# A change to a kernel

A Trainium2 kernel in raw Bass. Each change is traced through the code before it is run; then its result is given, and at the end why.

## The inputs

From the reference program:

~~~python
D_MODEL = 1024
BATCH = 1
SEQ = 128
DEPTH = 1
DEC_BATCH = 1
DEC_SEQ = 512
PAST_LEN = 128
GRID_W = 64
GLA_HEADS = 4
GLA_DK = D_MODEL // 16
GLA_DV = D_MODEL // 8
GLA_WIDTH = GLA_HEADS * GLA_DV
GATE_RANK = 16
GATE_NORM = 16.0
CHUNK = 64
POOL_WINDOWS = (2, 4, 8, 16)
POOL_GROUPS = 4
POOL_WIDTH = D_MODEL // 2
POOL_GC = POOL_WIDTH // POOL_GROUPS
MIX_WIDTH = GLA_WIDTH + POOL_WIDTH
N_EXPERTS = 16
CAPACITY_FACTOR = 2
D_FF_EXPERT = ((8 * D_MODEL // 3 + 127) // 128) * 128
SPLITS = (GLA_HEADS * GLA_DK, GLA_HEADS * GLA_DK, GLA_WIDTH, GLA_WIDTH, GATE_RANK, GATE_RANK, POOL_WIDTH)
IN_COLS = sum(SPLITS)
EPS = 1e-6
kernel_name = "hybrid_gla_pool_ecmoe_diffusion_step"
_drawn_inputs = setup_inputs
def setup_inputs(seed: int = 0) -> dict:
    key = jax.random.key(seed)
    ks = jax.random.split(key, 24)
    f32 = jnp.float32
    D = D_MODEL
    nrm = lambda k, shape, s: jax.random.normal(k, shape, f32) * s
    st_shape = (DEC_BATCH, DEPTH, GLA_HEADS, GLA_DK, GLA_DV)
    return {
        "x_prompt": nrm(ks[0], (BATCH, SEQ, D), 1.0),
        "x_sample": nrm(ks[1], (DEC_BATCH, DEC_SEQ, D), 1.0),
        "state_gla_fwd": nrm(ks[2], st_shape, 1.0),
        "state_gla_bwd": nrm(ks[3], st_shape, 1.0),
        "c": nrm(ks[4], (DEC_BATCH, D), 1.0),
        "c_ctx": nrm(ks[5], (D,), 1.0),
        "norm_mix_g": 1.0 + nrm(ks[6], (DEPTH, D), 0.02),
        "w_ada": nrm(ks[7], (DEPTH, D, 6 * D), 0.5 * D ** -0.5),
        "b_ada": nrm(ks[8], (DEPTH, 6 * D), 0.02),
        "w_in": nrm(ks[9], (DEPTH, D, IN_COLS), D ** -0.5),
        "w_a_up_f": nrm(ks[10], (DEPTH, GATE_RANK, GLA_HEADS * GLA_DK), GATE_RANK ** -0.5),
        "b_a_f": nrm(ks[11], (DEPTH, GLA_HEADS * GLA_DK), 0.1),
        "w_a_up_b": nrm(ks[12], (DEPTH, GATE_RANK, GLA_HEADS * GLA_DK), GATE_RANK ** -0.5),
        "b_a_b": nrm(ks[13], (DEPTH, GLA_HEADS * GLA_DK), 0.1),
        "gla_norm_g": 1.0 + nrm(ks[14], (DEPTH, GLA_DV), 0.02),
        "w_pool": nrm(ks[15], (DEPTH, POOL_GROUPS, POOL_GC, POOL_GC), POOL_GC ** -0.5),
        "pool_scale": 1.0 + nrm(ks[16], (DEPTH, POOL_WIDTH), 0.1),
        "w_out": nrm(ks[17], (DEPTH, MIX_WIDTH, D), MIX_WIDTH ** -0.5),
        "norm_ffn_g": 1.0 + nrm(ks[18], (DEPTH, D), 0.02),
        "w_router": nrm(ks[19], (DEPTH, D, N_EXPERTS), D ** -0.5),
        "w_e_gate": nrm(ks[20], (DEPTH, N_EXPERTS, D, D_FF_EXPERT), D ** -0.5),
        "w_e_up": nrm(ks[21], (DEPTH, N_EXPERTS, D, D_FF_EXPERT), D ** -0.5),
        "w_e_down": nrm(ks[22], (DEPTH, N_EXPERTS, D_FF_EXPERT, D), D_FF_EXPERT ** -0.5),
        "final_norm_g": 1.0 + nrm(ks[23], (D,), 0.02),
    }
def setup_inputs(seed=0):
    import zlib
    import numpy as np
    out = dict(_drawn_inputs(seed))
    spreads = {}
    factors = {'state_gla_fwd': 8.0,
     'state_gla_bwd': 8.0,
     'gla_norm_g': 8.0,
     'norm_ffn_g': 8.0,
     'final_norm_g': 2.905}
    for name, (base, spread) in spreads.items():
        noise = np.random.default_rng([zlib.crc32(name.encode()), seed]).standard_normal(out[name].shape)
        drawn = base * np.exp(spread * noise) if base else spread * noise
        out[name] = __import__('jax').numpy.asarray(drawn.astype(out[name].dtype))
    for name, factor in factors.items():
        out[name] = (out[name] * factor).astype(out[name].dtype)
    return out
~~~

## The kernel

This version passes the check below. Parts that the changes do not touch are left out, as marked.

~~~python
from contextlib import ExitStack
import concourse.bass as bass
from concourse import mybir
F32 = mybir.dt.float32
F32R = mybir.dt.float32r
U32 = mybir.dt.uint32
ALU = mybir.AluOpType
ACT = mybir.ActivationFunctionType
AX_X = mybir.AxisListType.X
P = 128
D = 1024
KD = D // P
L_LAT, L_CTX = 512, 128
T_LAT = L_LAT // P
TILES = T_LAT + 1
NTOK = L_LAT + L_CTX
LAT, CTX = 0, 1
HEADS, DK, DV, CHUNK = 4, 64, 128, 64
# ... lines 19 to 22 left out
EXPERTS = 16
FF = 2816
CAP_LAT, CAP_CTX = 2 * L_LAT // EXPERTS, 2 * L_CTX // EXPERTS
SLOTS = CAP_LAT + CAP_CTX
# ... lines 27 to 31 left out
TOK, ROW_TILES = 32, 3
PHASES, GROUPS = 2, 4
PHASE = FF // PHASES
GCOLS = PHASE // GROUPS
CH, DC = D // P, PHASE // P
RING, EXP_UNIT = 12, 3 * D
EXP_UNITS = 24
# ... lines 39 to 84 left out
K_ID, K_TRIF, K_TRIB, K_POOL, K_COLS = 0, 128, 256, 384, 384 + 8 * 128
# ... lines 86 to 94 left out
def state_slot(t, c, direction, start):
    first = (0, 9)[direction] if t < T_LAT else (18, 21)[direction]
    n = (2 * t if t < T_LAT else 0) + c
    return first + (n + (direction == 1) if start else n + (direction == 0))
def build(nc, x_prompt, x_sample, state_fwd, state_bwd, c, c_ctx, norm_mix_g, w_ada, b_ada, w_in,
# ... lines 100 to 103 left out
    with ctx:
        base = (nc.sbuf_base + 63) // 64 * 64
        KB = 1024
        RAW = base
        HT = RAW + PRE_RING * UNIT * 4
# ... lines 109 to 111 left out
        EX = DR + 40 * KB
# ... lines 113 to 134 left out
        parts_of = keep("parts_of", [P, 2])
# ... lines 136 to 139 left out
        mtab = keep("mtab", [P, 4, CH])
# ... lines 141 to 145 left out
        modrow = keep("modrow", [P, 2, 512])
# ... lines 147 to 161 left out
        S = at("S", [P, 24, HP, DV], F32, ST)
# ... lines 163 to 188 left out
        xn2 = at("xn2", [P, TILES, D], F32, HT)
# ... lines 190 to 193 left out
        xg = at("xg", [P, ROW_TILES, 256], F32, L0)
        xe = at("xe", [P, ROW_TILES, CH, TOK], F32, L0 + 3 * KB)
# ... lines 196 to 204 left out
        pr = at("pr", [P, TILES, EXPERTS], F32, tk)
# ... lines 206 to 208 left out
        gi = at("gi", [EXPERTS, SLOTS], U32, tk + 704)
        gif = at("gif", [EXPERTS, SLOTS], F32, tk + 1024)
        idxG = at("idxG", [P, EXPERTS * 3], U32, tk + 1344)
# ... lines 212 to 217 left out
        qtab = at("qtab", [EXPERTS, 4], F32, tk + 1952)
        spare = at("spare", [EXPERTS, TOK - CAP_CTX], F32, tk + 1984)
        rowsG = at("rowsG", [EXPERTS, 3, P], F32, EX + K_COLS * 4)
        rowsS = at("rowsS", [EXPERTS, 2, P], F32, EX + K_COLS * 4 + 1536)
        rowsW = at("rowsW", [EXPERTS, 2, P], F32, EX + K_COLS * 4 + 2560)
# ... lines 223 to 228 left out
        ident = const[:, K_ID:K_ID + P]
# ... lines 230 to 233 left out
        psum = ctx.enter_context(nc.psum_tensor("bank", [P, 8, 512], F32))
        bank = [psum[:, n, :] for n in range(8)]
# ... lines 236 to 261 left out
        xn2_dram = nc.dram_tensor("xn2_dram", (NTOK, D), F32).ap()
        acc_dram = nc.dram_tensor("acc_dram", (NTOK + TOK - CAP_CTX, D), F32).ap()
        rows_dram = nc.dram_tensor("rows_dram", (3, 2, D), F32).ap()
        def sem(name):
            return ctx.enter_context(nc.semaphore(name))
        vec_in, id_in, const_in, pos_in, w0_in = map(sem, ("vec_in", "id_in", "const_in", "pos_in", "w0_in"))
        pos_set, pos_ps, x_row, ada_used, scaled, w0_h, w0_l = map(sem, ("pos_set", "pos_ps", "x_row", "ada_used", "scaled", "w0_h", "w0_l"))
        tile_in = [sem(f"tile_in{t}") for t in range(TILES)]
        small_in, up_in, state_in, xs_out, x_back, fin_in = map(sem, ("small_in", "up_in", "state_in", "xs_out", "x_back", "fin_in"))
        raw_full = [sem(f"raw_full{n}") for n in range(RING)]
        ring_full = raw_full
        xg_in = [sem(f"xg_in{t}") for t in range(ROW_TILES)]
        acc_out, xn2_out, scattered, out_done, mod_in, q_set = map(sem, (
            "acc_out", "xn2_out", "scattered", "out_done", "mod_in", "q_set"))
        hi_done, lo_done, unit_used = map(sem, ("hi_done", "lo_done", "unit_used"))
        act_step, dve_step, pool_step = map(sem, ("act_step", "dve_step", "pool_step"))
        cleared, pool_turn = sem("cleared"), sem("pool_turn")
        padded = sem("padded")
        vecT_ps, vecT_sb, cond_set, parts_set = map(sem, ("vecT_ps", "vecT_sb", "cond_set", "parts_set"))
        x_pos, x_sq, x_rt, x_norm = map(sem, ("x_pos", "x_sq", "x_rt", "x_norm"))
        xT_act, xT_dve = map(sem, ("xT_act", "xT_dve"))
        mod_row, mod_ps, mod_done, gate_ps, gate_out, gate_in, gatef_sb = map(sem, ("mod_row", "mod_ps", "mod_done", "gate_ps", "gate_out", "gate_in", "gatef_sb"))
        xT_ps, hl_done, hc_done, h_hi, h_lo = map(sem, ("xT_ps", "hl_done", "hc_done", "h_hi", "h_lo"))
        wza_h, wza_l, za_ps, za_sb = map(sem, ("wza_h", "wza_l", "za_ps", "za_sb"))
        la_ps, la_abs, la_exp, la_min, la_ln, la_done = map(sem, ("la_ps", "la_abs", "la_exp", "la_min", "la_ln", "la_done"))
        win_ps, evac_act, evac_dve = map(sem, ("win_ps", "evac_act", "evac_dve"))
        g_s1, g_exp, g_kst, g_attn, g_kstT, g_mask, g_kcopy, g_kv, g_kvs = map(sem, (
            "g_s1", "g_exp", "g_kst", "g_attn", "g_kstT", "g_mask", "g_kcopy", "g_kv", "g_kvs"))
        scan_done, o_ps, o_sq, o_rt, o_n = map(sem, ("scan_done", "o_ps", "o_sq", "o_rt", "o_n"))
        p_ps, p_sb, m_ps, m_hi, m_lo = map(sem, ("p_ps", "p_sb", "m_ps", "m_hi", "m_lo"))
        wo_ps, wo_ev, x2_sq, x2_rt, x2_n = map(sem, ("wo_ps", "wo_ev", "x2_sq", "x2_rt", "x2_n"))
        xt_ps, xt_act, xt_dve, lg_ps, wrt_set, brow_ps, brow_set = map(sem, (
            "xt_ps", "xt_act", "xt_dve", "lg_ps", "wrt_set", "brow_ps", "brow_set"))
        r_sub, r_exp, r_pr, r_prT = map(sem, ("r_sub", "r_exp", "r_pr", "r_prT"))
        ada_in = [sem(f"ada_in{q}") for q in range(4)]
        gate_bias, x2_rc = map(sem, ("gate_bias", "x2_rc"))
        primed = sem("primed")
        topk, idx_ps, idx_sb = map(sem, ("topk", "idx_ps", "idx_sb"))
# ... lines 300 to 305 stand in the diff
        def pre_source(n):
            kind, b, kh = PRE[n]
            if kind == "ada":
                w, c0 = w_ada[0], b * 512
            elif kind == "win":
                w, c0 = w_in[0], WIN_BLOCKS[b]
            else:
                w, c0 = w_out[0], b * 512
            return rows(w[kh * 512:(kh + 1) * 512, c0:c0 + 512])
        def expert_source(e, first, kind, ph, q):
            rows_ = slice(parts_in(kind, q)[0], parts_in(kind, q)[-1] + 1)
            cols = slice(ph * PHASE, (ph + 1) * PHASE)
            if kind == "down":
                return w_e_down[0, first:EXPERTS][e, cols, :].rearrange("(p c) n -> p c n", c=DC)[:, rows_, :]
            w = (w_e_up if kind == "up" else w_e_gate)[0, first:EXPERTS]
            return w[e, :, cols].rearrange("(p c) n -> p c n", c=CH)[:, rows_, :]
# ... lines 322 to 325 left out
        def ring_need(j, i):
            return 16 * (pre_loads(EXP_SLOTS[j % RING], NPRE) + j // RING + 1) + i * (16 * (EXP_UNITS // RING))
        def unit(j, i):
            return NSPLIT + j + i * EXP_UNITS
        def tile_rows(dram, s):
            lo, hi = (0, L_LAT) if s == LAT else (L_LAT, NTOK)
# ... lines 332 to 338 left out
        def _(sp):
            def load(dst, src, done):
                sp.dma_start(dst, src).then_inc(done, 16)
# ... lines 342 to 347 left out
            for n in range(NPRE):
                if n >= FRONT:
                    last = [q for q in range(n) if pre_slot(q) == pre_slot(n)]
                    if last and PRE[last[-1]][0] == "ada":
                        _, b, kh = PRE[last[-1]]
                        sp.wait_ge(ada_used, ada_count(b, kh))
                    elif last:
                        sp.wait_ge(lo_done, split_count(last[-1]))
                    elif pre_slot(n) in SPLIT_SLOTS:
                        sp.wait_ge(unit_used, split_count(split_user(pre_slot(n))))
                    else:
                        sp.wait_ge(w0_l, 1)
                load(pre_place(n).rearrange("p (k n) -> p k n", k=4), pre_source(n),
                     raw_full[pre_slot(n)])
                if n == WOUT0:
                    sp.wait_ge(g_s1, TILES)
                    for h in range(2):
                        sp.dma_start(gfab[64 * h:64 * h + 64, :], b_ada[0:1, 5 * D + 512 * h:5 * D + 512 * h + 512].broadcast_to([64, 512])).then_inc(gate_bias, 16)
                    for q in range(4):
                        sp.dma_start(gfc[32 * q:32 * q + 32, :], b_ada[0:1, 5 * D + 256 * q:5 * D + 256 * q + 256].broadcast_to([32, 256])).then_inc(gate_bias, 16)
                if n == FRONT - 1:
                    load(wza[:, :, :], rows(w_in[0, :, 1536:1568]), small_in)
                    load(wpool[:, :, :], w_pool[0].rearrange("g c d -> c g d"), small_in)
                    load(wrt[:, :, :], rows(w_router[0]), small_in)
                    load(const[:, P:K_COLS], consts[:, P:K_COLS], const_in)
            def expert_load(j, e, first):
                load(ring_unit(j), expert_source(e, first, *BODY[j]), ring_full[EXP_SLOTS[j % RING]])
            def fill(n):
                if n < 2:
                    sp.wait_ge(lo_done, split_count(max(pre_last(n), pre_last(n + 1))))
                elif n == 2:
                    sp.wait_ge(unit_used, NSPLIT)
                elif n == 8:
# ... lines 381 to 387 stand in the diff
                if j < RING:
                    fill(j)
                else:
                    sp.wait_ge(unit_used, unit(j - RING, 0) + 1)
                expert_load(j, 0, 0)
            with sp.Fori(0, EXPERTS - 1) as i:
                for j in range(EXP_UNITS):
                    sp.wait_ge(unit_used, unit(j - RING + EXP_UNITS, i) + 1)
                    expert_load(j, i, 1)
            sp.wait_ge(unit_used, unit(RING + 1, EXPERTS - 1) + 1)
            sp.wait_ge(scattered, 32 * (EXPERTS - 1))
            for t in range(TILES):
                load(acc_sb[:, t, :], acc_dram[t * P:(t + 1) * P, :], tile_in[t])
            sp.dma_start(fin_g[:, :], final_norm_g.unsqueeze(0).broadcast_to([P, D])).then_inc(fin_in, 16)
            for t in range(TILES):
                sp.wait_ge(f_done, t + 1)
                dst = y_sample[0, t * P:(t + 1) * P, :] if t < T_LAT else y_prompt[0]
                load(dst, acc_sb[:, t, :], out_done)
            sp.wait_ge(out_done, 16 * TILES)
        @block.gpsimd
        def _(pool):
            n = [0]
            def step(ins):
                n[0] += 1
                ins.then_inc(pool_step, 1)
                pool.wait_ge(pool_step, n[0])
# ... lines 414 to 420 left out
            step(nc.gpsimd.memset(wup[:, :], 0.0))
# ... lines 422 to 429 left out
            pool.dma_start(tile_rows(xs_dram, LAT), x_all[:, 0:T_LAT, :]).then_inc(xs_out, 16)
            pool.wait_ge(xs_out, 16)
            pool.wait_ge(la_done, TILES)
            for direction, st in ((0, state_fwd), (1, state_bwd)):
                t, ch = (0, 0) if direction == 0 else (T_LAT - 1, 1)
                slot = state_slot(t, ch, direction, True)
                for hp in range(HP):
                    pool.dma_start(S[:, slot, hp, :], st[0, 0, 2 * hp:2 * hp + 2].rearrange("a d v -> (a d) v")).then_inc(state_in, 16)
# ... lines 438 to 445 left out
            for a in range(3):
                for st in range(2):
                    pool.dma_start(rows_dram[a, st].rearrange("(k p) -> k p", p=P), mrows[2 * KD * a + st:2 * KD * a + 2 * KD:2, :]).then_inc(gate_out, 16)
            pool.wait_ge(gate_out, 96)
            for st in range(2):
                pool.dma_start(gate_a[:, st, :], rows_dram[0, st:st + 1, :].broadcast_to([P, D])).then_inc(gate_in, 16)
            pool.wait_ge(o_ps, TILES)
            pool.wait_ge(state_in, 16 * 8)
            pool.dma_start(x2[:, 0:T_LAT, :], tile_rows(xs_dram, LAT)).then_inc(x_back, 16)
            pool.dma_start(x2[:, T_LAT, :], x_prompt[0]).then_inc(x_back, 16)
            pool.dma_start(mtab[:, :, :], rows_dram[1:3].rearrange("a s (p c) -> p (a s) c", c=CH)).then_inc(mod_in, 16)
            pool.wait_ge(m_ps, HEADS + 1)
            for q in range(4):
                nc.gpsimd.memset(qtab[:, q:q + 1], float(q)).then_inc(q_set, 1)
            for s in range(TOK - CAP_CTX):
                nc.gpsimd.memset(spare[:, s:s + 1], float(4 * (NTOK + s))).then_inc(q_set, 1)
            for t in range(TILES):
                tok = slice(t * P, (t + 1) * P)
                pool.wait_ge(wo_ev, 2 * t + 2)
                pool.dma_start(acc_dram[tok, :], x2[:, t, :]).then_inc(acc_out, 16)
# ... lines 466 to 473 stand in the diff
                    in_offset=bass.IndirectOffsetOnAxis(ap=idx, axis=0)).then_inc(xg_in[t], 16)
# ... lines 475 to 484 stand in the diff
                step(nc.gpsimd.memset(iota[64 * h:64 * h + 64, 0, 0:1], float(h)))
            for q in range(4):
                step(nc.gpsimd.memset(iota[32 * q:32 * q + 32, 1, 0:1], float(q)))
            w = 1
            while w < P:
                for a in range(2):
                    step(nc.gpsimd.tensor_scalar(iota[:, a, w:2 * w], iota[:, a, 0:w], float(2 * w * (a + 1)), None, ALU.add))
                w *= 2
            for t in range(TILES):
                a = t // T_LAT
                nc.gpsimd.tensor_scalar(own[:, t, :], iota[:, a, :], float(t * P * 2 * (a + 1)), idx_f[:, a:a + 1], ALU.add, ALU.is_equal).then_inc(own_set, 1)
            steps0 = n[0]
            def rows_of(i):
                for t in range(ROW_TILES):
                    pool.wait_ge(xg_in[t], 16 * i + 16)
                pool.wait_ge(xe_t, 3 * i + 3)
                nc.gpsimd.tensor_copy(idx_g[:, :], idxG[:, bass.ds(3 * i + 3, 3)]).then_inc(pool_step, 1)
                pool.wait_ge(pool_step, 2 * i + steps0 + 1)
                pool.sem_inc(pool_turn, 1)
                for t in range(ROW_TILES):
# ... lines 505 to 508 left out
                pool.sem_inc(pool_turn, 1)
                for a, y in ((0, yab), (1, yc)):
                    nc.gpsimd.indirect_dma_start(
# ... lines 512 to 514 left out
                        compute_op=ALU.add).then_inc(scattered, 16)
                pool.wait_ge(scattered, 32 * i + 32)
                pool.sem_inc(y_free, 1)
            pool.wait_ge(acc_out, 16 * (TILES + 1))
            pool.sem_inc(y_free, 1)
# ... lines 520 to 522 left out
        def _(act):
# ... lines 524 to 527 left out
            def step(ins):
                n[0] += 1
                ins.then_inc(act_step, 1)
                act.wait_ge(act_step, n[0])
            def high(u):
                act.wait_ge(raw_full[pre_slot(u)], 16 * (pre_loads(pre_slot(u), u) + 1))
                if pre_split(u) < SPLIT:
                    if slot_user(u) is not None:
                        act.wait_ge(unit_used, split_count(slot_user(u)))
# ... lines 537 to 563 left out
            def mod_rows(b):
# ... lines 565 to 568 left out
                nc.scalar.copy(modrow[:, q % 2, :], ada_bank(b)[:, :]).then_inc(mod_row, 1)
# ... lines 570 to 599 left out
            for b in range(4):
# ... lines 601 to 613 left out
                for t in range(TILES) if b == 3 else range(0, TILES, 2):
                    if t < TILES - 1:
                        act.wait_ge(win_ps, (TILES - 1) * b + t + 1)
                    else:
                        act.wait_ge(unit_used, split_count(WIN0 + 2 * b + 1))
# ... lines 619 to 652 left out
            def mix_high(blocks, ctx_bank, done):
                for q, (m, b) in enumerate(blocks):
                    act.wait_ge(m_ps, done + q + 1)
                    nc.scalar.activation(mix[:, 0:T_LAT, 0, mix_at(m), :], bank[b][:, :].rearrange("p (t n) -> p t n", t=T_LAT),
                                         ACT.Copy, scale=mix_scale(m)).then_inc(m_hi, 1)
                act.wait_ge(m_ps, done + HEADS + 1)
# ... lines 659 to 692 left out
            def exps(t):
                act.wait_ge(r_sub, t + 1)
                nc.scalar.activation(pr[:, t, :], pr[:, t, :], ACT.Exp, accum_out=prs[:, t:t + 1]).then_inc(r_exp, 1)
# ... lines 696 to 706 left out
            nc.scalar.activation(xn2[:, T_LAT, :], x2[:, T_LAT, :], ACT.Copy, scale=rstd[:, T_LAT:TILES]).then_inc(x2_n, 1)
# ... lines 708 to 710 left out
            def silu(ph, i):
                act.wait_ge(unit_used, unit(8 * ph + 3, i) + 1)
                act.wait_ge(hid_done, 2 * i + ph + 1)
                nc.scalar.activation(sg[:, :, :], psum[:, 0:ROW_TILES, 0:GCOLS], ACT.Silu).then_inc(silu_done, 1)
            act.sem_inc(silu_done, 1)
# ... lines 716 to 730 left out
        def _(dve):
            n = [0]
            def step(ins):
                n[0] += 1
                ins.then_inc(dve_step, 1)
                dve.wait_ge(dve_step, n[0])
# ... lines 737 to 780 left out
            def modulated(k):
                for s, lo, hi, done in ((LAT, 0, L_LAT, hl_done), (CTX, L_LAT, NTOK, hc_done)):
                    nc.vector.tensor_scalar(hT[:, k, lo:hi], hT[:, k, lo:hi], scaleA[:, k, s:s + 1],
                                            modT[:, k, s:s + 1], ALU.mult, ALU.add).then_inc(done, 1)
# ... lines 785 to 852 left out
            def gla_decays(t):
# ... lines 854 to 869 left out
                for a in range(2):
                    ins = nc.vector.tensor_tensor(kss[:, a].rearrange("p h (c t) -> p (h c) t", c=2),
# ... lines 872 to 877 left out
            def scores(t):
# ... lines 879 to 884 left out
                for par in range(2):
                    ins = nc.vector.tensor_tensor(attn[:, t].rearrange("p (h q) t -> p h q t", q=2)[:, :, par], scratch[par][:, 0], scratch[par][:, 1], ALU.add)
# ... lines 887 to 892 left out
            def scan(t, ch, direction, signal=None):
                a, b = state_slot(t, ch, direction, True), state_slot(t, ch, direction, False)
                for hp in range(HP):
                    ins = nc.vector.scalar_tensor_tensor(out=S[:, b, hp, :], in0=S[:, a, hp, :], scalar=dec[:, t, direction, hp, ch:ch + 1],
# ... lines 897 to 921 left out
            nc.vector.scalar_tensor_tensor(out=scaleF[:, :, :], in0=modT[:, 32:40, :], scalar=1.0, in1=gf, op0=ALU.add, op1=ALU.mult).then_inc(mod_done, 1)
# ... lines 923 to 935 left out
            def mix_low(blocks, ctx_bank, done):
                for q, (m, b) in enumerate(blocks):
                    dve.wait_ge(m_hi, done + q + 1)
                    nc.vector.scalar_tensor_tensor(out=mix[:, 0:T_LAT, 1, mix_at(m), :], in0=bank[b][:, :].rearrange("p (t n) -> p t n", t=T_LAT),
                                                   scalar=mix_scale(m), in1=mix[:, 0:T_LAT, 0, mix_at(m), :], op0=ALU.mult, op1=ALU.subtract).then_inc(m_lo, 1)
                dve.wait_ge(m_hi, done + 2 * HEADS)
                for m, _ in blocks:
                    h = m % HEADS
                    nc.vector.scalar_tensor_tensor(out=mix[:, T_LAT, 1, mix_at(m), :], in0=bank[ctx_bank][:, h * P:(h + 1) * P],
                                                   scalar=mix_scale(m), in1=mix[:, T_LAT, 0, mix_at(m), :], op0=ALU.mult, op1=ALU.subtract).then_inc(m_lo, 1)
            def o_norm(tiles, pair):
# ... lines 947 to 949 left out
                for t in tiles:
# ... lines 951 to 954 left out
                    nc.vector.tensor_tensor(on[:, t], on[:, t], proj[:, t, 3, :].rearrange("p (h v) -> p h v", h=HEADS), ALU.mult).then_inc(o_n, 1)
# ... lines 956 to 963 left out
            for st in (LAT, CTX):
                nc.vector.tensor_tensor(wrtS[:, st], wrt[:, :, :], scaleF[:, :, st].unsqueeze(2).broadcast_to([P, KD, EXPERTS]), ALU.mult).then_inc(wrt_set, 1)
# ... lines 966 to 970 left out
            def residual(t, half):
# ... lines 972 to 974 left out
                else:
                    dve.wait_ge(unit_used, split_count(WOUT0 + 2 * half + 1))
                step(nc.vector.tensor_tensor(wtmp[:, :], bank[2 * (t % 2) + half][:, :], gate_a[:, CTX if t == T_LAT else LAT, cols], ALU.mult))
                nc.vector.tensor_tensor(x2[:, t, cols], x2[:, t, cols], wtmp[:, :], ALU.add).then_inc(wo_ev, 1)
                dve.wait_ge(wo_ev, 2 * t + half + 1)
            def norm2(t):
                dve.wait_ge(x2_rt, t + 1)
                step(nc.vector.reciprocal(rstd[:, t:t + 1], rstd[:, t:t + 1]))
                nc.vector.tensor_scalar(xn2[:, t, :], x2[:, t, :], rstd[:, t:t + 1], None, ALU.mult).then_inc(x2_n, 1)
# ... lines 984 to 988 left out
            def less_max(t):
                dve.wait_ge(lg_ps, t + 1)
                lg = bank[7][:, t * EXPERTS:(t + 1) * EXPERTS]
                step(nc.vector.reduce_max(prm[:, t:t + 1], lg, AX_X))
                nc.vector.tensor_scalar(pr[:, t, :], lg, prm[:, t:t + 1], None, ALU.subtract).then_inc(r_sub, 1)
            def share(t):
                dve.wait_ge(r_exp, t + 1)
                step(nc.vector.reciprocal(prs[:, t:t + 1], prs[:, t:t + 1]))
                nc.vector.tensor_scalar(pr[:, t, :], pr[:, t, :], prs[:, t:t + 1], None, ALU.mult).then_inc(r_pr, 1)
            def best(first, s, last):
                work = prT_l[:, :] if first == 0 else prT_c[:, :]
                step(nc.vector.max(gv[:, s:s + 8], work))
                step(nc.vector.max_index(gi[:, s:s + 8], gv[:, s:s + 8], work))
                if not last:
                    step(nc.vector.match_replace(work, gv[:, s:s + 8], work, -1.0))
# ... lines 1004 to 1007 left out
                residual(t, 0)
                turned_row(t - 1)
                residual(t, 1)
                norm2(t)
                less_max(t - 1)
            for t in range(T_LAT - 1):
                share(t)
            turned_row(T_LAT - 1)
            less_max(T_LAT - 1)
            share(T_LAT - 1)
# ... lines 1018 to 1024 stand in the diff
                    residual(T_LAT, 1)
                if r == 2:
                    dve.wait_ge(x2_rt, TILES)
                    nc.vector.reciprocal(rstd[:, T_LAT:TILES], rstd[:, T_LAT:TILES]).then_inc(x2_rc, 1)
                if r == 5:
# ... lines 1030 to 1049 stand in the diff
            for d in range(2):
                slot_rows(quarters(rowsG[:, 2, :])[:, :, CAP_CTX * d:CAP_CTX * d + CAP_CTX], gif[:, CAP_LAT:SLOTS], CAP_CTX, 4, 4.0, ALU.add).then_inc(topk, 1)
            slot_rows(rowsS[:, 0, :].rearrange("e (h s) -> e h s", h=2), gif[:, 0:CAP_LAT], CAP_LAT, 2, 2.0, ALU.add).then_inc(topk, 1)
            slot_rows(quarters(rowsS[:, 1, :])[:, :, 0:CAP_CTX], gif[:, CAP_LAT:SLOTS], CAP_CTX, 4, 4.0, ALU.add).then_inc(topk, 1)
            slot_rows(quarters(rowsS[:, 1, :])[:, :, CAP_CTX:TOK], spare[:, :], TOK - CAP_CTX, 4, 1.0, ALU.add).then_inc(topk, 1)
# ... lines 1055 to 1080 stand in the diff
                dve.wait_ge(hT_done, 6 * i + 3 * ph + 3)
                nc.vector.tensor_tensor(hid[:, :, :], sg[:, :, :], psum[:, 3:3 + ROW_TILES, 0:GCOLS], ALU.mult).then_inc(hid_done, 1)
                dve.wait_ge(hid_done, 2 * i + ph + 2)
                for t in range(ROW_TILES):
                    nc.vector.transpose(hidT[:, ph, t], hid[:, t, :].rearrange("p (r c) -> p c r", c=DC)).then_inc(hT_done, 1)
            def weigh(i, last):
                dve.wait_ge(unit_used, unit(EXP_UNITS - 1, i) + 1)
                dve.wait_ge(gate_set, i + 1)
                dve.wait_ge(y_free, i + 1)
                nc.vector.scalar_tensor_tensor(out=yab[:, :], in0=bank[6][:, :], scalar=gate_cur[:, 0:1], in1=gfab[:, :], op0=ALU.mult, op1=ALU.mult).then_inc(y_done, 1)
                if not last:
                    nc.vector.scalar_tensor_tensor(out=yc[:, :], in0=bank[7][:, 0:256], scalar=gate_cur[:, 1:2], in1=gfc[:, :], op0=ALU.mult, op1=ALU.mult).then_inc(y_done, 1)
                    dve.wait_ge(y_done, 2 * i + 4)
                    return
                dve.wait_ge(padded, 1)
                for q in range(4):
                    r = slice(32 * q, 32 * q + 32)
                    nc.vector.scalar_tensor_tensor(out=ycw[r, 256 * q:256 * q + 256], in0=bank[7][r, 0:256], scalar=gate_cur[r, 1:2], in1=gfc[r, :],
                                                   op0=ALU.mult, op1=ALU.mult).then_inc(y_done, 1)
            def expert(i, last):
                nc.vector.tensor_copy(gate_cur[:, :], gateW[:, bass.ds(2 * i, 2)]).then_inc(gate_set, 1)
# ... lines 1102 to 1110 stand in the diff
            nc.vector.tensor_tensor(gfc[:, :], gfc[:, :], bank[7][:, 0:256], ALU.add).then_inc(gatef_sb, 1)
            dve.wait_ge(gatef_sb, 2)
            dve.sem_inc(y_done, 2)
            with dve.Fori(0, EXPERTS - 1) as i:
                expert(i, False)
            expert(EXPERTS - 1, True)
            def gathered(t):
                dve.wait_ge(tile_in[t], 32)
                dve.wait_ge(own_ps, 2 * t + 2)
                nc.vector.tensor_tensor(acc_sb[:, t, :], acc_sb[:, t, :], last_bank(t), ALU.add).then_inc(f_add, 1)
            def final(t):
                dve.wait_ge(f_rt, t + 1)
                step(nc.vector.reciprocal(rstd[:, t:t + 1], rstd[:, t:t + 1]))
                if t < T_LAT:
                    dve.wait_ge(f_add, t + 1)
                nc.vector.scalar_tensor_tensor(out=acc_sb[:, t, :], in0=acc_sb[:, t, :] if t < T_LAT else last_bank(t), scalar=rstd[:, t:t + 1],
                                               in1=fin_g[:, :], op0=ALU.mult, op1=ALU.mult).then_inc(f_done, 1)
# ... lines 1128 to 1138 left out
        def _(pe):
            def product(out, xh, xl, wh, wl, first, last):
                nc.tensor.matmul(out, xh, wh, start=first, stop=False)
# ... lines 1142 to 1153 left out
            nc.tensor.transpose(bank[7][:, 0:V_ROWS], vecs[:, :], ident[0:V_ROWS, 0:V_ROWS]).then_inc(vecT_ps, 1)
# ... lines 1155 to 1231 left out
            def first_block(kk, wh, wl):
                pe.wait_ge(h_hi, kk + 1)
                pe.wait_ge(h_lo, kk + 1)
                for t in range(TILES):
                    tok = slice(t * P, (t + 1) * P)
                    last = product(bank[t][:, :], hT_part(0, kk)[:, tok], hT_part(1, kk)[:, tok], wh[:, kk % 4, :], wl[:, kk % 4, :], kk == 0, kk == KD - 1)
                    if kk == KD - 1:
                        last.then_inc(win_ps if t < TILES - 1 else unit_used, 1)
# ... lines 1240 to 1258 left out
            for b in range(1, 4):
                for kh in range(2):
# ... lines 1261 to 1263 left out
                    for t in range(TILES):
                        tok = slice(t * P, (t + 1) * P)
# ... lines 1266 to 1273 left out
                        if t == TILES - 1:
                            last.then_inc(unit_used, 1)
# ... lines 1276 to 1353 left out
            nc.tensor.transpose(bank[6][0:48, 0:P], modT[:, 16:40, :].rearrange("p k s -> p (k s)"), ident).then_inc(mod_ps, 1)
            def o_rows(t):
                for hp in range(HP):
# ... lines 1357 to 1359 left out
                    for a in range(2):
                        for ch in range(2):
                            tok = slice(ch * CHUNK, (ch + 1) * CHUNK)
# ... lines 1363 to 1378 left out
            def mixed(t, half, kh, ks):
# ... lines 1380 to 1391 left out
                if ks[-1] == 3:
                    if t == TILES - 1:
                        last.then_inc(unit_used, 1)
                    elif not start:
                        last.then_inc(wo_ps, 1)
            def turn_row(t):
                pe.wait_ge(x2_n, t + 1)
                for q in range(2):
                    if t >= 1:
                        if q == 0:
                            pe.wait_ge(xt_act, t)
                        else:
                            pe.wait_ge(xt_dve, t)
                    for k in range(4):
                        last = nc.tensor.transpose(bank[4 + q][:, k * P:(k + 1) * P], xn2[:, t, (4 * q + k) * P:(4 * q + k + 1) * P], ident)
                    last.then_inc(xt_ps, 1)
            def logits(t):
                st = CTX if t == T_LAT else LAT
                if t == 0:
                    pe.wait_ge(wrt_set, 2)
                    pe.wait_ge(brow_set, 1)
                if t < T_LAT:
                    pe.wait_ge(xt_act, t + 1)
                    pe.wait_ge(xt_dve, t + 1)
                else:
                    pe.wait_ge(xt_act, t + 2)
                out = bank[7][:, t * EXPERTS:(t + 1) * EXPERTS]
                for k in range(KD):
                    nc.tensor.matmul(out, xT[:, k, :], wrtS[:, st, k, :], start=k == 0, stop=False)
                nc.tensor.matmul(out, ident[0:2, st:st + 1].broadcast_to([2, P]), brow[:, :], start=False, stop=True).then_inc(lg_ps, 1)
# ... lines 1422 to 1426 left out
            for m, b in HEAD_MIX:
                if b == 7:
                    pe.wait_ge(o_n, TILES)
                for t in range(T_LAT):
                    last = nc.tensor.transpose(bank[b][:, t * P:(t + 1) * P], on[:, t, m, :], ident)
                last.then_inc(m_ps, 1)
            for m, _ in HEAD_MIX:
                last = nc.tensor.transpose(bank[HEAD_CTX][:, m * P:(m + 1) * P], on[:, T_LAT, m, :], ident)
# ... lines 1435 to 1441 left out
            for t in range(T_LAT):
# ... lines 1443 to 1445 left out
                if t >= 1:
                    turn_row(t - 1)
                mixed(t, 1, 0, every)
                mixed(t, 1, 1, every)
                if t >= 1:
                    logits(t - 1)
            mixed(T_LAT, 0, 0, every)
            turn_row(T_LAT - 1)
            mixed(T_LAT, 0, 1, range(2))
            logits(T_LAT - 1)
            mixed(T_LAT, 0, 1, range(2, 4))
            pe.wait_ge(r_pr, T_LAT)
            for t in range(T_LAT):
                last = nc.tensor.transpose(bank[6][0:EXPERTS, t * P:(t + 1) * P], pr[:, t, :], ident)
# ... lines 1460 to 1491 stand in the diff
                kind, ph, q = BODY[j]
                w = ring_unit(j)
                b = t if kind == "gate" else ROW_TILES + t
                for n, c in enumerate(parts_in(kind, q)):
                    for g in range(GROUPS):
                        last = nc.tensor.matmul(bank[b][32 * g:32 * g + 32, 0:GCOLS], xe[:, t, c, :], w[:, n, GCOLS * g:GCOLS * g + GCOLS], start=c == 0, stop=c == CH - 1)
                return last
            def down(j, i):
                kind, ph, q = BODY[j]
                w = ring_unit(j)
                for n, c in enumerate(parts_in(kind, q)):
                    first, stop = ph == 0 and c == 0, ph == PHASES - 1 and c == DC - 1
                    for h in range(2):
                        for t in range(2):
                            r = 64 * h + 32 * t
                            nc.tensor.matmul(bank[6][r:r + 32, :], hidT[:, ph, t, c, :], w[:, n, 512 * h:512 * h + 512], start=first, stop=stop)
                    for g in range(4):
                        last = nc.tensor.matmul(bank[7][32 * g:32 * g + 32, 0:256], hidT[:, ph, 2, c, :], w[:, n, 256 * g:256 * g + 256], start=first, stop=stop)
# ... lines 1510 to 1526 stand in the diff
                            pe.wait_ge(silu_done, 2 * i + ph + 1)
                        elif kind == "up":
                            pe.wait_ge(hid_done, 2 * i + ph + 1)
                        else:
                            pe.wait_ge(hT_done, 6 * i + 3 * ph + 6)
                        if kind == "down" and ph == 0:
                            pe.wait_ge(y_done, 2 * i + 2)
                    loaded(j, i)
                    if kind == "down":
                        down(j, i)
                        continue
                    for t in range(ROW_TILES):
                        if j == 0:
                            pe.wait_ge(xe_done, 3 * i + t + 1)
                        last = into(j, t)
                    last.then_inc(unit_used, 1)
            for i in range(EXPERTS):
                expert(i, i == 0)
            def last_rows(t):
# ... lines 1546 to 1552 left out
                for half in range(2):
                    cols = slice(half * 512, half * 512 + 512)
                    r = slice(64 * half, 64 * half + 64)
                    if t == TILES - 1:
                        nc.tensor.matmul(bank[b + half], ident, acc_sb[:, t, cols], start=True, stop=False)
# ... lines 1558 to 1604 left out
~~~

## The check

Each version is built for the chip and then run in the instruction-level simulator with its race detector on. The run must end, and the outputs must be finite and agree with the reference within bounds. A version can fail by a data race, a semaphore race, a deadlock, NaN or inf, wrong values, a read of memory that it has not written, or a refusal by the build. The simulator fills memory that was never written with NaN and refuses most reads of bytes that still belong to an earlier tile.

## Change 1, to the kernel above

~~~diff
--- before.py
+++ after.py
@@ -300,6 +300,7 @@
         xe_t, xe_m, xe_done = map(sem, ("xe_t", "xe_m", "xe_done"))
         silu_done, hid_done, hT_done, y_done, gate_set = map(sem, ("silu_done", "hid_done", "hT_done", "y_done", "gate_set"))
         y_free = sem("y_free")
+        xn2_ctx = sem("xn2_ctx")
         f_sq, f_rt, f_done, f_add, own_ps, own_set = map(sem, ("f_sq", "f_rt", "f_done", "f_add", "own_ps", "own_set"))
         def rows(ap):
             return ap.rearrange("(k p) n -> p k n", p=P)
@@ -381,7 +382,8 @@
                     sp.wait_ge(x2_n, TILES)
                     sp.wait_ge(acc_out, 16 * (TILES + 1))
                 elif n == 10:
-                    sp.wait_ge(xn2_out, 16 * TILES)
+                    sp.wait_ge(xn2_out, 16 * T_LAT)
+                    sp.wait_ge(xn2_ctx, 16)
                     sp.wait_ge(xt_ps, 2 * TILES)
                     sp.wait_ge(lg_ps, TILES)
             for j in range(EXP_UNITS):
@@ -466,8 +468,8 @@
                 if t == 0:
                     pool.dma_start(acc_dram[NTOK:, :], x2[0:TOK - CAP_CTX, t, :]).then_inc(acc_out, 16)
                 pool.wait_ge(x2_n, t + 1)
-                pool.dma_start(xn2_dram[tok, :], xn2[:, t, :]).then_inc(xn2_out, 16)
-            pool.wait_ge(xn2_out, 16 * TILES)
+                pool.dma_start(xn2_dram[tok, :], xn2[:, t, :]).then_inc(xn2_out if t < T_LAT else xn2_ctx, 16)
+            pool.wait_ge(xn2_out, 16 * T_LAT)
             def gather(t, idx):
                 nc.gpsimd.indirect_dma_start(
                     out=xg[:, t, :], out_offset=None, in_=xn2_dram.rearrange("t (q n) -> (t q) n", q=4),
@@ -475,10 +477,12 @@
             pool.wait_ge(unit_used, NSPLIT)
             pool.wait_ge(idx_sb, 1)
             gather(0, idxG[:, 0:1])
+            pool.wait_ge(idx_sb, 2)
             gather(1, idxG[:, 1:2])
-            pool.wait_ge(idx_sb, 2)
+            pool.wait_ge(idx_sb, 3)
+            pool.wait_ge(xn2_ctx, 16)
             gather(2, idxG[:, 2:3])
-            pool.wait_ge(idx_sb, 4)
+            pool.wait_ge(idx_sb, 5)
             nc.gpsimd.memset(ycw[:, :], 0.0).then_inc(padded, 1)
             step(nc.gpsimd.tensor_copy(idx_f[:, :], idxS[:, 2 * EXPERTS - 2:2 * EXPERTS]))
             for h in range(2):
@@ -1018,7 +1022,32 @@
             residual(T_LAT, 0)
             dve.wait_ge(r_prT, 1)
             dve.wait_ge(mod_in, 16)
+            dve.sem_inc(hid_done, 1)
+            dve.sem_inc(hT_done, 3)
             step(nc.vector.tensor_copy(prT_l[:, :], bank[6][0:EXPERTS, :]))
+            def slot_rows(out, slots, n, q, scalar, add):
+                return nc.vector.scalar_tensor_tensor(out=out, in0=slots.unsqueeze(1).broadcast_to([EXPERTS, q, n]), scalar=scalar,
+                                                      in1=qtab[:, 0:q].unsqueeze(2).broadcast_to([EXPERTS, q, n]), op0=ALU.mult, op1=add)
+            def quarters(table):
+                return table.rearrange("e (q s) -> e q s", q=4)
+            def rows_tile(i, t):
+                dve.wait_ge(xg_in[t], 16 * i + 16)
+                nc.vector.transpose(xe[:, t], xg[:, t, :].rearrange("p (r c) -> p c r", c=CH)).then_inc(xe_t, 1)
+                st = LAT if t < 2 else CTX
+                dve.wait_ge(xe_t, 3 * i + t + 1)
+                nc.vector.tensor_tensor(xe[:, t], xe[:, t], mtab[:, 2 + st, :].unsqueeze(2).broadcast_to([P, CH, TOK]), ALU.mult).then_inc(xe_m, 1)
+                dve.wait_ge(xe_m, 3 * i + t + 1)
+                nc.vector.tensor_tensor(xe[:, t], xe[:, t], mtab[:, st, :].unsqueeze(2).broadcast_to([P, CH, TOK]), ALU.add).then_inc(xe_done, 1)
+            def rows_in(i):
+                dve.wait_ge(unit_used, unit(15, i) - EXP_UNITS + 1)
+                for t in range(ROW_TILES):
+                    rows_tile(i, t)
+            def tile_rows_of(t):
+                step(nc.vector.tensor_copy(gif[:, TOK * t:TOK * t + TOK], gi[:, TOK * t:TOK * t + TOK]))
+                slot_rows(quarters(rowsG[:, t, :]), gif[:, TOK * t:TOK * t + TOK], TOK, 4, 4.0, ALU.add).then_inc(topk, 1)
+            def tile_index(t):
+                dve.wait_ge(idx_ps, t + 1)
+                nc.vector.tensor_copy(idxG[:, :].rearrange("p (e t) -> p e t", t=3)[:, :, t], bank[(4, 5, 1)[t]][:, 0:EXPERTS]).then_inc(idx_sb, 1)
             for r in range(CAP_LAT // 8):
                 best(0, 8 * r, r == CAP_LAT // 8 - 1)
                 if r == 1:
@@ -1030,20 +1059,17 @@
                     less_max(T_LAT)
                 if r == 6:
                     share(T_LAT)
-            def slot_rows(out, slots, n, q, scalar, add):
-                return nc.vector.scalar_tensor_tensor(out=out, in0=slots.unsqueeze(1).broadcast_to([EXPERTS, q, n]), scalar=scalar,
-                                                      in1=qtab[:, 0:q].unsqueeze(2).broadcast_to([EXPERTS, q, n]), op0=ALU.mult, op1=add)
-            def quarters(table):
-                return table.rearrange("e (q s) -> e q s", q=4)
-            step(nc.vector.tensor_copy(gif[:, 0:CAP_LAT], gi[:, 0:CAP_LAT]))
-            dve.wait_ge(q_set, 4 + TOK - CAP_CTX)
-            for t in range(2):
-                slot_rows(quarters(rowsG[:, t, :]), gif[:, TOK * t:TOK * t + TOK], TOK, 4, 4.0, ALU.add).then_inc(topk, 1)
+                if r == 3:
+                    dve.wait_ge(q_set, 4 + TOK - CAP_CTX)
+                    tile_rows_of(0)
+                if r == 4:
+                    tile_index(0)
+            tile_rows_of(1)
+            rows_tile(0, 0)
             dve.wait_ge(r_prT, 2)
             step(nc.vector.tensor_copy(prT_c[:, :], bank[7][0:EXPERTS, P:2 * P]))
             best(L_LAT, CAP_LAT, False)
-            dve.wait_ge(idx_ps, 1)
-            nc.vector.tensor_copy(idxG[:, :].rearrange("p (e t) -> p e t", t=3)[:, :, 0:2], bank[4][:, 0:2 * EXPERTS].rearrange("p (t e) -> p e t", t=2)).then_inc(idx_sb, 1)
+            tile_index(1)
             best(L_LAT, CAP_LAT + 8, True)
             step(nc.vector.tensor_copy(gif[:, CAP_LAT:SLOTS], gi[:, CAP_LAT:SLOTS]))
             step(nc.vector.tensor_scalar(gif[:, CAP_LAT:SLOTS], gif[:, CAP_LAT:SLOTS], float(L_LAT), None, ALU.add))
@@ -1055,26 +1081,12 @@
             nc.vector.tensor_copy(rowsW[:, 0, :].rearrange("e (h s) -> e h s", h=2), gv[:, 0:CAP_LAT].unsqueeze(1).broadcast_to([EXPERTS, 2, CAP_LAT])).then_inc(topk, 1)
             nc.vector.tensor_copy(quarters(rowsW[:, 1, :])[:, :, 0:CAP_CTX], gv[:, CAP_LAT:SLOTS].unsqueeze(1).broadcast_to([EXPERTS, 4, CAP_CTX])).then_inc(topk, 1)
             nc.vector.memset(quarters(rowsW[:, 1, :])[:, :, CAP_CTX:TOK], 0.0).then_inc(topk, 1)
-            dve.wait_ge(idx_ps, 2)
-            nc.vector.tensor_copy(idxG[:, :].rearrange("p (e t) -> p e t", t=3)[:, :, 2], bank[1][:, 0:EXPERTS]).then_inc(idx_sb, 1)
-            dve.wait_ge(idx_ps, 3)
-            tables = bank[5][:, EXPERTS:5 * EXPERTS].rearrange("p (a t e) -> p a e t", a=2, t=2)
+            tile_index(2)
+            dve.wait_ge(idx_ps, 4)
+            tables = bank[2][:, 0:4 * EXPERTS].rearrange("p (a t e) -> p a e t", a=2, t=2)
             nc.vector.tensor_copy(idxS[:, :].rearrange("p (e t) -> p e t", t=2), tables[:, 0]).then_inc(idx_sb, 1)
             nc.vector.tensor_copy(gateW[:, :].rearrange("p (e t) -> p e t", t=2), tables[:, 1]).then_inc(idx_sb, 1)
-            dve.wait_ge(idx_sb, 4)
-            dve.sem_inc(hid_done, 1)
-            dve.sem_inc(hT_done, 3)
-            def rows_in(i, first):
-                if not first:
-                    dve.wait_ge(unit_used, unit(15, i) - EXP_UNITS + 1)
-                for t in range(ROW_TILES):
-                    dve.wait_ge(xg_in[t], 16 * i + 16)
-                    nc.vector.transpose(xe[:, t], xg[:, t, :].rearrange("p (r c) -> p c r", c=CH)).then_inc(xe_t, 1)
-                    st = LAT if t < 2 else CTX
-                    dve.wait_ge(xe_t, 3 * i + t + 1)
-                    nc.vector.tensor_tensor(xe[:, t], xe[:, t], mtab[:, 2 + st, :].unsqueeze(2).broadcast_to([P, CH, TOK]), ALU.mult).then_inc(xe_m, 1)
-                    dve.wait_ge(xe_m, 3 * i + t + 1)
-                    nc.vector.tensor_tensor(xe[:, t], xe[:, t], mtab[:, st, :].unsqueeze(2).broadcast_to([P, CH, TOK]), ALU.add).then_inc(xe_done, 1)
+            dve.wait_ge(idx_sb, 5)
             def activated(ph, i):
                 dve.wait_ge(silu_done, 2 * i + ph + 2)
                 dve.wait_ge(unit_used, unit(8 * ph + 7, i) + 1)
@@ -1102,9 +1114,10 @@
                 for ph in range(PHASES):
                     activated(ph, i)
                 if not last:
-                    rows_in(i + 1, False)
+                    rows_in(i + 1)
                 weigh(i, last)
-            rows_in(0, True)
+            rows_tile(0, 1)
+            rows_tile(0, 2)
             dve.wait_ge(gate_bias, 96)
             dve.wait_ge(gate_ps, 2)
             nc.vector.tensor_tensor(gfab[:, :], gfab[:, :], bank[6][:, :], ALU.add).then_inc(gatef_sb, 1)
@@ -1460,32 +1473,33 @@
             last.then_inc(r_prT, 1)
             mixed(T_LAT, 1, 0, every)
             mixed(T_LAT, 1, 1, every)
-            turn_row(T_LAT)
-            logits(T_LAT)
-            pe.wait_ge(r_pr, TILES)
-            nc.tensor.transpose(bank[7][0:EXPERTS, P:2 * P], pr[:, T_LAT, :], ident).then_inc(r_prT, 1)
             def turn_table(out, table):
                 return nc.tensor.transpose(out, table, ident[0:EXPERTS, 0:EXPERTS])
-            pe.wait_ge(topk, 2)
-            for t in range(2):
-                last = turn_table(bank[4][:, t * EXPERTS:(t + 1) * EXPERTS], rowsG[:, t, :])
-            last.then_inc(idx_ps, 1)
-            pe.wait_ge(topk, 4)
-            turn_table(bank[1][:, 0:EXPERTS], rowsG[:, 2, :]).then_inc(idx_ps, 1)
-            pe.wait_ge(topk, 10)
-            for a, table in enumerate((rowsS, rowsW)):
-                for t in range(2):
-                    k = 1 + 2 * a + t
-                    last = turn_table(bank[5][:, k * EXPERTS:(k + 1) * EXPERTS], table[:, t, :])
-            last.then_inc(idx_ps, 1)
-            pe.wait_ge(parts_set, 1)
-            for h in range(2):
-                last = nc.tensor.matmul(bank[6][64 * h:64 * h + 64, :], parts_of[:, LAT:LAT + 1].broadcast_to([P, 64]), modrow[:, h, :], start=True, stop=True)
-            last.then_inc(gate_ps, 1)
-            for q in range(4):
-                last = nc.tensor.matmul(bank[7][32 * q:32 * q + 32, 0:256], parts_of[:, CTX:CTX + 1].broadcast_to([P, 32]),
-                                        modrow[:, q // 2, q % 2 * 256:q % 2 * 256 + 256], start=True, stop=True)
-            last.then_inc(gate_ps, 1)
+            def turn_rows(t, done):
+                pe.wait_ge(topk, done)
+                turn_table(bank[(4, 5, 1)[t]][:, 0:EXPERTS], rowsG[:, t, :]).then_inc(idx_ps, 1)
+            def turn_probs():
+                pe.wait_ge(r_pr, TILES)
+                nc.tensor.transpose(bank[7][0:EXPERTS, P:2 * P], pr[:, T_LAT, :], ident).then_inc(r_prT, 1)
+            def turn_results():
+                pe.wait_ge(parts_set, 1)
+                pe.wait_ge(topk, 10)
+                for a, table in enumerate((rowsS, rowsW)):
+                    for t in range(2):
+                        k = 2 * a + t
+                        last = turn_table(bank[2][:, k * EXPERTS:(k + 1) * EXPERTS], table[:, t, :])
+                last.then_inc(idx_ps, 1)
+                for h in range(2):
+                    last = nc.tensor.matmul(bank[6][64 * h:64 * h + 64, :], parts_of[:, LAT:LAT + 1].broadcast_to([P, 64]), modrow[:, h, :], start=True, stop=True)
+                last.then_inc(gate_ps, 1)
+                for q in range(4):
+                    last = nc.tensor.matmul(bank[7][32 * q:32 * q + 32, 0:256], parts_of[:, CTX:CTX + 1].broadcast_to([P, 32]),
+                                            modrow[:, q // 2, q % 2 * 256:q % 2 * 256 + 256], start=True, stop=True)
+                last.then_inc(gate_ps, 1)
+            turn_row(T_LAT)
+            turn_rows(0, 1)
+            logits(T_LAT)
+            turn_probs()
             def loaded(j, i):
                 pe.wait_ge(ring_full[EXP_SLOTS[j % RING]], ring_need(j, i))
             def into(j, t):
@@ -1510,17 +1524,26 @@
                 last.then_inc(unit_used, 1)
             def expert(i, first):
                 if first:
-                    for t in range(ROW_TILES):
-                        pe.wait_ge(xe_done, t + 1)
-                        for j in range(4):
-                            if t == 0:
-                                loaded(j, i)
+                    turn_rows(1, 2)
+                    pe.wait_ge(xe_done, 1)
+                    for j in range(8):
+                        if j == 4:
+                            pe.wait_ge(hid_done, 1)
+                        if j == 7:
+                            turn_rows(2, 4)
+                        loaded(j, i)
+                        into(j, 0)
+                    turn_results()
+                    pe.wait_ge(xe_done, 3)
+                    pe.wait_ge(idx_sb, 5)
+                    for j in range(8):
+                        if j == 4:
+                            pe.wait_ge(hid_done, 1)
+                        for t in range(1, ROW_TILES):
                             last = into(j, t)
-                            if t == ROW_TILES - 1:
-                                last.then_inc(unit_used, 1)
-                    pe.wait_ge(idx_sb, 4)
+                        last.then_inc(unit_used, 1)
                 for j, (kind, ph, q) in enumerate(BODY):
-                    if first and j < 4:
+                    if first and j < 8:
                         continue
                     if q == 0:
                         if kind == "gate":
~~~

### Trace

1. The hunks in order.
- Semaphore `xn2_ctx` is added.
- SP `fill(10)` waits `xn2_out` 64 and `xn2_ctx` 16, in place of `xn2_out` 80.
- Pool: the row-tile-4 store of `xn2_dram` signals `xn2_ctx`. The gathers wait `idx_sb` 1, 2, 3 and the tail waits 5.
- DVE: `hid_done` +1 and `hT_done` +3 move ahead of the best loop. `tile_rows_of(0)` runs at r==3, `tile_index(0)` at r==4, then `tile_rows_of(1)`, `rows_tile(0, 0)` and `tile_index(1)`. The index tables come from banks 4, 5 and 1, the result tables from bank 2. `rows_in` loses its `first` argument.
- PE: `turn_rows(0, 1)` stands between `turn_row(T_LAT)` and `logits(T_LAT)`. The first expert runs tile 0 over j 0..7, with `turn_rows(1, 2)`, `turn_rows(2, 4)` and `turn_results()` inside, then tiles 1 and 2.

2. Counts on `topk`. `tile_rows_of(0)` gives 1 and `tile_rows_of(1)` gives 2. The two `rowsG[:, 2, :]` writes give 4. Three `rowsS` writes give 7. Two `rowsW` copies and the memset give 10. PE waits 1, 2, 4 and 10. All agree, and every increment comes from DVE in program order.

3. Counts on `idx_ps` and `idx_sb`. PE increments `idx_ps` four times: tables 0, 1, 2 and results. DVE waits 1, 2 and 3 in `tile_index`, then 4. `idx_sb` reaches 1, 2, 3, then 5 after the `idxS` and `gateW` copies. Pool waits 1 before `gather(0`, 2 before `gather(1`, 3 before `gather(2` and 5 before it reads `idxS`. These agree.

4. Xn2 stores. T=0..3 raise `xn2_out` to 64, t=4 raises `xn2_ctx` to 16. Gathers 0 and 1 fetch latent rows (indices below 4*512) and wait for 64. Gather 2 fetches context rows and waits for `xn2_ctx` 16. Its index table starts from `float(L_LAT)` added to `gif`, so the split matches the rows. Each wait is for the full sum of its semaphore, so no partial DMA completion can satisfy it.

5. Is there a wait cycle? DVE at r==4 waits `idx_ps` 1. PE gives it after `turn_row(T_LAT)`, which needs `x2_n` 5, which ACT gives after `x2_rc`, which DVE gives at r==2. That lies before r==4, so no cycle there. At `rows_tile(0, 0)` DVE waits `xg_in[0]` 16. Pool's gather needs `unit_used` NSPLIT (PE passed `mixed(T_LAT, 1, 1, every)`) and `idx_sb` 1, given at r==4. PE's `turn_probs` needs `r_pr` 5, which `share(T_LAT)` at r==6 gives. `turn_rows(1, 2)` needs `topk` 2, given before `rows_tile(0, 0)`. At j==7 PE waits `topk` 4, which DVE reaches after `tile_index(1)`, whose `idx_ps` 2 is already issued. `turn_results` waits `topk` 10, which DVE reaches before `tile_index(2)`'s wait on `idx_ps` 3, and PE gave that at j==7. No cycle is found. SP's units 0..7 wait for nothing that depends on these steps; units 8 and 10 wait on finished `xn2` and `lg_ps` work.

6. Banks in the first expert. Tile 0 writes bank 0 (gate) and bank 3 (up). Bank 0 was last read by `residual(T_LAT, 0)`, which is before DVE's `topk` increments that PE has waited for. Bank 3 was last read by `residual(3, 1)`, earlier still. Tiles 1 and 2 write banks 1, 4, 2 and 5. PE waits `idx_sb` 5 first, which follows DVE's reads of bank 1, bank 2, bank 4 and bank 5. Each `into` group starts on c==0 in its own quadrant, so one group's flag clearing leaves the others alone. These places hold.

7. `turn_rows(1, 2)` writes bank 5. `turn_row(T_LAT)` also filled bank 5, but `logits(T_LAT)` stands between them and waits `pe.wait_ge(xt_act, t + 2)`, that is 6. The copies out of banks 4 and 5 are over by then. Closed by that line.

8. `turn_rows(0, 1)` writes `bank[4][:, 0:EXPERTS]`. Who else holds bank 4? Immediately before it, `turn_row(T_LAT)` transposes xn2 tile 4 into `bank[4 + q]`: q=0 fills columns 0..511 of bank 4 and raises `xt_ps` to 9; q=1 fills bank 5 and raises it to 10. These must be copied to `xT` before `logits(T_LAT)`. For t < T_LAT the PE waits both `xt_act` t+1 and `xt_dve` t+1. For T_LAT it waits only `xt_act` 6, so `xt_act` goes 4 to 6: ACT makes both copies, one of them from bank 4. The ACT copy lines are left out, but this wait and the data path force such a read of bank 4 after `xt_ps` 9.

9. What orders that ACT read before the new PE write? In the old order the table transpose came after `logits(T_LAT)`, hence after `xt_act` 6. Now the only wait in front is `pe.wait_ge(topk, done)` with done = 1. Does `topk` 1 imply that ACT has finished? DVE raises it at r==3. Up to there it has waited on `r_prT` 1, `mod_in`, the `wo_ps`/`unit_used` waits of `residual`, `x2_rt` 5 and `q_set`. None follows the T_LAT transposes; `x2_rt` even precedes `x2_n`. `less_max(T_LAT)`, which depends on `lg_ps` 5 and so on the copies, comes only at r==5. So `topk` 1 carries nothing about `xt_act` 5 or 6.

10. The `xt_act` wait inside `turn_row(T_LAT)` is for value 4, the previous row. It does not cover row 4's copy. PE may finish the eight transposes, find `topk` at 1 and write columns 0..15 of bank 4 while ACT is reading the whole bank. The bytes overlap: columns 0..15 of k=0 of the context row's transpose. The Trainium skill (PSUM page) also says that a TensorE write and a ScalarE read of one bank and quadrant at once raise a collision, with no arbitration. If the write lands first, the context logits for part of the tokens take table values, so values could go wrong as well.

11. Remaining places. `tile_index(0)` reads bank 4 after `idx_ps` 1, in order. The early `hid_done` and `hT_done` increments give the same totals, and only later waits use them. `xe[:, 0]` is written after `share(T_LAT)`, so `logits(T_LAT)` has finished. The lines that lay out `L0`'s other tenants are left out, so nothing is concluded about the earlier gather into `xg`.

12. Weighing. Counts, hangs and other banks hold on the printed lines. The unordered pair on bank 4, ACT's copy of the last turned row against PE's `turn_rows(0, 1)`, exists on every schedule as a missing order. The race detector should report it before any value is compared. The forecast is a data race in PSUM bank 4.

Verdict before the run: it fails with a data race (chance of passing: 6 in 100).

### Result

The version failed with a data race.

~~~text
PsumBankConflict: PSUM bank conflict (core 0): PE WRITE(bank) and the earlier Activation READ(bank) both use PSUM bank 4, partitions 0-31, and nothing orders them: the earlier instruction is Activation instruction #193 and engine PE is only synchronized with Activation instructions through #192.
Prior Instruction I-1084 : ACT TensorCopy wait:S[lg_ps]>=4 out=[dt.float32@xT_117_set:[[1024, 128], [1, 512]]] in=[dt.float32@bank_set+2048:[[4096, 128], [1, 512]]]  update:S[xt_act]++1
Current Instruction I-3534 :  PE Matmult wait:S[topk]>=1 out=[dt.float32@bank_set+2048:[[4096, 128], [1, 16]]] in=[dt.float32@const_53_set:[[1408, 16], [1, 16]], dt.float32@rowsG_146_set:[[384, 16], [1, 128]]] start_tensor_calc=True stop_tensor_calc=True is_transpose=True tile_size=(32, 128) tile_position=(0, 0)  update:S[idx_ps]++1
~~~

## Trying a fix

Steps 8 to 10 found it. I-1084 is ACT's `xt_act` copy out of bank 4; I-3534 is `turn_rows(0, 1)`, waiting only `topk` 1. PE is synchronized through Activation #192, not #193. `xt_act` 6 must precede that write.

~~~diff
--- before.py
+++ after.py
@@ -1498,4 +1498,5 @@
                 last.then_inc(gate_ps, 1)
             turn_row(T_LAT)
+            pe.wait_ge(xt_act, TILES + 1)
             turn_rows(0, 1)
             logits(T_LAT)
~~~

Six increments of `xt_act` cover both ACT copies of row 4, so the write to bank 4 follows them. Those copies need only `xt_ps` and `lg_ps` 4, already issued by PE, so no wait cycle arises; `logits(T_LAT)` waits for the same count. The remaining risk is the earlier gather into `xg` and the earlier `rowsG` write, whose memory may have other tenants on left-out lines. Passing is likelier than not. Chance of passing: 73 in 100.

The patched version passed the check.

The pass confirms that the missing order on bank 4 was the only fault the check could find; the patched version was not run on a chip. The added wait cures the fault. `turn_rows(0, 1)` still precedes `logits(T_LAT)` but no longer overlaps ACT's copies of row 4. "`xt_act` 6 must precede that write" is too strong: only bank 4's copy must. The message has PE synchronized with every ACT instruction before that copy, and row 4's other copy cannot be among them, so bank 4's copy comes first and gives 5. The waits that the forecast gives the second copy stand on left-out lines. Moving table 0 to a free bank, in both `turn_rows` and `tile_index`, would be another place to mend.

## Why change 1 failed

The deciding rule is in the PSUM page of the Trainium skill: accesses of two engines to one bank and quadrant must be ordered. Before the change, table 0 followed `logits(T_LAT)` on PE, and that block's `pe.wait_ge(xt_act, t + 2)` ordered the write after ACT's copies. On a chip an overlap raises `PSUM_COLLISION` and can spoil data, and an early write would also replace transposed values. Not run on a chip.

The trace in hindsight. Steps 8 to 10 decided it, and step 9 in particular. They hold. Step 8 inferred the ACT copy of bank 4 from left-out lines, and the message confirms it. Step 5 also leaned partly on left-out ACT lines (`fill` itself is printed), and step 11 left the tenants of `L0` open. The patched version keeps the change's early increments, table writes and gathers, and its run ended without a deadlock or a reported race there. Step 10's wrong logits were never observed, since the race was reported first.

To carry over. When a PE write to a PSUM bank is hoisted above a block on the same queue, list the waits in that block and check whether one of them, here `xt_act` 6 in `logits(T_LAT)`, ordered the write after another engine's read of that bank.
